# A change to a kernel

A Trainium2 kernel in raw Bass. Each change is traced through the code before it is run; then its result is given, and at the end why.

## The inputs

From the reference program:

~~~python
D_MODEL = 1024
BATCH = 1
SEQ = 512
DEPTH = 2
CHUNK = 64
N_MIXERS = 4
GROUP_W = D_MODEL // N_MIXERS
RET_HEADS = 4
RET_DIM = GROUP_W // RET_HEADS
SWA_Q_HEADS = 4
SWA_KV_HEADS = 2
SWA_DIM = GROUP_W // SWA_Q_HEADS
SWA_WINDOW = 128
SWA_PREV_CHUNKS = SWA_WINDOW // CHUNK - 1
MLA_HEADS = 4
MLA_NOPE = GROUP_W // MLA_HEADS
MLA_ROPE = MLA_NOPE // 2
MLA_V = GROUP_W // MLA_HEADS
MLA_Q_RANK = 3 * GROUP_W // 4
MLA_KV_RANK = GROUP_W // 2
QBLOCK = 128
S5_GROUP_CH = 16
S5_GROUPS = GROUP_W // S5_GROUP_CH
S5_STATE = 64
XA_HEADS = 4
XA_DIM = D_MODEL // XA_HEADS
MEM_TOKENS = 256
PEER_HEADS = 8
PEER_NKEYS = 128
PEER_EXPERTS = PEER_NKEYS * PEER_NKEYS
PEER_TOPK = 16
PEER_HALF = 128
PEER_BLOCK = 128
ROPE_THETA = 10000.0
EPS = 1e-6
NEG = -1e30
RET_COLS = 4 * RET_HEADS * RET_DIM
SWA_COLS = SWA_Q_HEADS * SWA_DIM + 2 * SWA_KV_HEADS * SWA_DIM
MLA_COLS = MLA_Q_RANK + MLA_KV_RANK + MLA_ROPE
S5_COLS = GROUP_W
N_IN = RET_COLS + SWA_COLS + MLA_COLS + S5_COLS
~~~

The reference program's inputs, by name, type and shape:

~~~text
x: float32 [1, 512, 1024]
mem: float32 [1, 256, 1024]
positions: int32 [1, 512]
g_mix: float32 [2, 1024]
w_in: float32 [2, 1024, 2144]
swa_sinks: float32 [2, 4]
swa_gq: float32 [2, 64]
swa_gk: float32 [2, 64]
mla_g_cq: float32 [2, 192]
mla_g_ckv: float32 [2, 128]
mla_w_uq: float32 [2, 192, 384]
mla_w_ukv: float32 [2, 128, 512]
mla_gq: float32 [2, 96]
mla_gk: float32 [2, 96]
s5_a_re: float32 [2, 16, 64]
s5_a_im: float32 [2, 16, 64]
s5_log_dt: float32 [2, 16]
s5_b_re: float32 [2, 16, 64, 16]
s5_b_im: float32 [2, 16, 64, 16]
s5_c_re: float32 [2, 16, 16, 64]
s5_c_im: float32 [2, 16, 16, 64]
s5_d: float32 [2, 256]
s5_w_glu: float32 [2, 256, 512]
g_out: float32 [2, 1024]
w_out: float32 [2, 1024, 1024]
g_xa: float32 [2, 1024]
g_mem: float32 [2, 1024]
xa_wq: float32 [2, 1024, 1024]
xa_wk: float32 [2, 1024, 1024]
xa_wv: float32 [2, 1024, 1024]
xa_wo: float32 [2, 1024, 1024]
xa_gq: float32 [2, 256]
xa_gk: float32 [2, 256]
g_ffn: float32 [2, 1024]
peer_wq: float32 [2, 1024, 2048]
peer_keys: float32 [2, 8, 2, 128, 128]
peer_u: float32 [2, 16384, 1024]
peer_v: float32 [2, 16384, 1024]
~~~

## The kernel

This version passes the check below. Parts that the changes do not touch are left out, as marked.

~~~python
import math
import numpy as np
import concourse.bass as bass
from concourse import mybir
from contextlib import ExitStack
F32 = mybir.dt.float32
I32 = mybir.dt.int32
U32 = mybir.dt.uint32
F32R = mybir.dt.float32r
ALU = mybir.AluOpType
ACT = mybir.ActivationFunctionType
AX = mybir.AxisListType
P = 128
DM = 1024
SEQ = 512
DEPTH = 2
CHUNK = 64
GW = 256
KT = DM // P
TT = SEQ // P
HD = 64
NH = 4
MEM = 256
MT = MEM // P
Q_RANK, KV_RANK, ROPE = 192, 128, 32
MD = HD + ROPE
XD = 256
PH, TOPK, NKEY = 8, 16, 128
EPS = 1e-6
NEG = -1e30
TWO_PI = 2 * math.pi
ALIGN = 256
# ... lines 33 to 35 left out
Z_TOK = 1888
GATE_GROUP = 4
Z_BLOCKS = [(0, 512), (512, 512), (1024, 512), (1536, 352)]
class Prepared:
    SIZE = TT * (Q_RANK + KV_RANK) + TT * 8 * HD + 2 * TT * 8 * (HD // 2)
    def __init__(self, store):
        self.xn = store[:, 0:TT * DM].rearrange("p (t d) -> p t d", t=TT)
        self.g = store[:, TT * DM:(TT + 1) * DM]
        at = 0
        def take(*shape):
            nonlocal at
            n = math.prod(shape)
            v = store[:, at:at + n]
            at += n
            return v
        self.lat = take(TT, Q_RANK + KV_RANK).rearrange("p (t d) -> p t d", t=TT)
        self.rot = take(TT, 8, HD).rearrange("p (t h d) -> p t h d", t=TT, h=8)
        self.t1, self.t2 = (take(TT, 8, HD // 2).rearrange("p (t h d) -> p t h d", t=TT, h=8) for n in range(2))
class Tally:
    def __init__(self):
        self.n = 0
    def one(self):
        self.n += 1
        return 1
# ... lines 60 to 64 left out
class Shared:
    def __init__(self, nc, i):
        self.nc, self.i = nc, i
        self.layer = None
    def at(self, name, ahead=0):
        v = self.i[name][bass.ds(self.layer + ahead, 1)]
        axes = " ".join("abcde"[:len(v.shape) - 1])
        rest = axes[2:]
        return v.rearrange(f"o {axes} -> (o a) {rest}") if rest else v.rearrange("o a -> (o a)")
# ... lines 74 to 115 left out
def norm_scalar(e, tiles, junk, ss, ms, squares_ready, to_root, rooted, loads=()):
# ... lines 117 to 127 left out
def norm_vector(e, done, tl, tiles, gains, xn, ss, ms, rs, squares_ready, to_root, rooted, rows_ready, loads=()):
    for t in range(len(tiles) + 1):
        if t < len(tiles):
            e.wait_ge(squares_ready, t + 1)
            e.tensor_scalar(ms[:, t:t + 1], ss[:, t:t + 1], 1.0 / DM, EPS, ALU.mult, ALU.add).then_inc(to_root, 1)
        if t:
# ... lines 134 to 137 left out
            e.wait_ge(rooted, t)
            e.reciprocal(rs[:, at], ms[:, at]).then_inc(done, tl.one())
# ... lines 140 to 163 stand in the diff
        e.wait_ge(freed[owners[n - 8]], owners[:n - 7].count(owners[n - 8]))
def transpose_job(e, dst, srcs, ident, pe_jobs):
    for k, s in enumerate(srcs):
# ... lines 167 to 180 left out
def tile_quarter(a, t, half):
# ... lines 182 to 190 stand in the diff
        self.loaded = sems[3:3 + self.RAW]
    def load(self, e):
        self.load_some(e, 0, KT * len(self.blocks))
    def load_some(self, e, lo, hi):
        for i in range(lo, hi):
            rows, col, width, _, _ = self.blocks[i // KT]
            if i >= self.RAW:
                e.wait_ge(self.split, i - self.RAW + 1)
            e.dma_start(self.raw[:, i % self.RAW, 0:width], rows[:, i % KT, col:col + width]).then_inc(self.loaded[i % self.RAW], 16)
    def round_first(self, e, pe_jobs):
        self.round_block(e, 0, pe_jobs, 0, self.SPLIT)
    def round_block(self, e, b, pe_jobs, lo=0, hi=KT):
# ... lines 203 to 218 left out
    def multiply(self, e, b, high, low, columns, owners, freed, pe_jobs, ready=None):
# ... lines 220 to 242 left out
class Unit:
    def __init__(self, scores, nk, scale, mask, sink, values, width, out, turned):
        self.scores, self.nk, self.scale, self.mask, self.sink = scores, nk, scale, mask, sink
        self.values, self.width, self.out, self.turned = values, width, out, turned
RING = 3
# ... lines 248 to 282 left out
def attend_vector(e, k, units, base, owners, done, tl, pe_jobs, vector_freed, s_ring, m, negm, sums, rsum, esink,
                  s_ready, p_ready, sink_ready):
    for s in range(len(units) + O_LAG):
        if s < len(units):
# ... lines 287 to 291 left out
            src, dst = k.bank[n % 8][:, 0:w], s_ring[:, s % RING, 0:w]
# ... lines 293 to 318 left out
def attend_scalar(e, k, units, base, pe_jobs, scalar_freed, s_ring, p_ring, pt_ring, negm, sums, esink,
                  s_ready, p_ready, sink_ready):
    for s in range(len(units) + T_LAG):
        if s < len(units):
# ... lines 323 to 329 left out
            e.activation(p_ring[:, s % RING, 0:w], s_ring[:, s % RING, 0:w], ACT.Exp, bias=negm[:, s:s + 1],
                         accum_out=sums[:, s:s + 1]).then_inc(p_ready, 1)
        old = s - T_LAG
        if old >= 0:
# ... lines 334 to 337 left out
            w = u.nk * P
# ... lines 339 to 345 stand in the diff
    freed = {"V": vector_freed, "A": scalar_freed}
    blocks = Z_BLOCKS + [(Z_TOK, GW)]
# ... lines 348 to 354 stand in the diff
                                                            ("are", "aim", "dt", "adt", "th", "red", "cred", "den", "nr", "t1", "t2"))
        nzr, nzi = (k.sb("s5_" + n, [P, 8], ctx=c, filled=False) for n in ("nzr", "nzi"))
        ti = k.sb("s5_ti", [P, 8], I32, ctx=c, filled=False)
        pw = k.sb("s5_pw", [P, 4, 8], ctx=c, filled=False)
        q1, q2 = (y[:, 2 * n:2 * n + 2, :, :].rearrange("p t m d -> p (t m) d") for n in range(2))
        with nc.Block() as block:
            @block.sync
            def _(e):
# ... lines 363 to 367 left out
                stream.load_some(e, stream.RAW, KT * len(blocks))
# ... lines 369 to 375 stand in the diff
                e.wait_ge(par_loaded, 48)
# ... lines 377 to 391 left out
            @block.vector
# ... lines 393 to 400 stand in the diff
                e.tensor_tensor(adt[:, :], are[:, :], dt[:, :], ALU.mult).then_inc(adt_ready, 1)
# ... lines 402 to 496 left out
def s5_scan(k, z, uT, y, s5, pre):
# ... lines 498 to 500 left out
    with ExitStack() as c:
# ... lines 502 to 510 left out
        with nc.Block() as block:
# ... lines 512 to 539 left out
            def _(e):
# ... lines 541 to 574 left out
                cc, ss = bcast(k.cos[:, :, :], 2, 8), bcast(k.sin[:, :, :], 2, 8)
# ... lines 576 to 605 left out
            def _(e):
                for t in range(TT):
                    e.activation(sig[:, t, 0:Q_RANK], z[:, t, C_CQ:C_CKV], ACT.Square, accum_out=lst[:, t:t + 1]).then_inc(lat_squared, 1)
                    e.activation(yg[:, t // 2, t % 2 * KV_RANK:(t % 2 + 1) * KV_RANK], z[:, t, C_CKV:C_KR], ACT.Square,
                                 accum_out=lst[:, TT + t:TT + t + 1]).then_inc(lat_squared, 1)
# ... lines 611 to 613 left out
                for t in range(TT):
                    e.activation(pre.lat[:, t, 0:Q_RANK], z[:, t, C_CQ:C_CKV], ACT.Copy, scale=lrs[:, t:t + 1]).then_inc(lat_made, 1)
                    e.activation(pre.lat[:, t, Q_RANK:], z[:, t, C_CKV:C_KR], ACT.Copy, scale=lrs[:, TT + t:TT + t + 1]).then_inc(lat_made, 1)
# ... lines 617 to 619 left out
                for t in range(TT):
# ... lines 621 to 632 stand in the diff
    widths = [SEQ - P * j for j in range(TT)]
    starts = [sum(widths[:j]) for j in range(TT)]
    NW, HALF = 6, ROPE // 2
    with ExitStack() as c:
        def sb(name, shape, dt=F32):
# ... lines 638 to 644 stand in the diff
        turned = sb("turned", [P, 2 * NH, SEQ])
        rT = mT = turned
# ... lines 647 to 653 stand in the diff
        qr = sb("qr", [P, TT, NW, HD])
# ... lines 655 to 684 left out
        def turn_heads(e, done, tl, x, turns):
            x1, x2 = x[:, :, :, HD:HD + HALF], x[:, :, :, HD + HALF:MD]
            cc, ss = (bcast(f[:, :, :].rearrange("p t (d two) -> p t d two", two=2)[:, :, :, 0], 2, NH) for f in (k.cos, k.sin))
# ... lines 688 to 692 left out
        with nc.Block() as block:
            @block.sync
            def _(e):
# ... lines 696 to 701 left out
                e.dma_start(wukv[:, :], k.at("mla_w_ukv")).then_inc(w_loaded, 16)
# ... lines 703 to 708 stand in the diff
                e.memset(turned[HD:P, :, :], 0.0).then_inc(zeroed, 1)
# ... lines 710 to 713 left out
                e.wait_ge(win_squared, 1)
# ... lines 715 to 729 left out
            def _(e):
                tl = Tally()
                done = vec
                def settle():
                    e.wait_ge(done, tl.n)
# ... lines 735 to 741 left out
                for n, (r, col) in enumerate(((P, 0), (HD, 1), (P, 0))):
                    e.wait_ge(pe_jobs, n + 1)
                    gain = (gcq if n < 2 else gckv)[0:r, col:col + 1]
# ... lines 745 to 797 left out
                e.tensor_reduce(var[:, :], sq[:, :, :], AX.X, ALU.add).then_inc(done, tl.one())
                settle()
                e.tensor_scalar(var[:, :], var[:, :], 1.0 / HD, EPS, ALU.mult, ALU.add).then_inc(to_root, 1)
                e.wait_ge(rooted, 3)
                e.reciprocal(rs[:, :], var[:, :]).then_inc(done, tl.one())
                settle()
                e.tensor_tensor(sq[:, :, :], cen[:, :, :], bcast(rs[:, :], 2, HD), ALU.mult).then_inc(done, tl.one())
# ... lines 805 to 812 stand in the diff
                        some = slice(column(kind, t, heads[0]), column(kind, t, heads[-1]) + 1)
# ... lines 814 to 844 left out
            def _(e):
# ... lines 846 to 856 left out
                for n in range(J_UP, J_RS):
                    e.wait_ge(pe_jobs, n + 1)
                    t = (n - J_UP) // 2
                    if (n - J_UP) % 2 == 0:
                        src = k.bank[n % 8][:, 0:NH * MD].rearrange("p (h d) -> p h d", h=NH)
                        e.activation(mq[:, t, :, :], src, ACT.Copy)
                        e.activation(kf[:, t, :, :], src, ACT.Square).then_inc(scalar_freed, 1)
                    else:
                        e.activation(kv[:, t, :], k.bank[n % 8][:, :], ACT.Copy)
                        src = k.bank[n % 8][:, :].rearrange("p (h two d) -> p h two d", two=2, h=NH)[:, :, 0, :]
# ... lines 867 to 906 left out
            def _(e):
# ... lines 908 to 945 left out
                for n in range(J_FULL, base):
# ... lines 947 to 950 left out
                    src = mq if h < NH else kf
# ... lines 952 to 995 left out
def mix_cross(k, y, memory, ffn_gain, ffn_stream):
    nc = k.nc
# ... lines 998 to 1003 stand in the diff
    freed = {"V": vector_freed, "A": scalar_freed}
    G = TT * 4
    def v_freed(n):
        return owners[:n + 1].count("V")
    def a_freed(n):
        return owners[:n + 1].count("A")
    with ExitStack() as c:
# ... lines 1011 to 1023 stand in the diff
        kT = flat[:, MT * DM:].rearrange("p (h a n) -> p h a n", h=NH, a=2)
        qT = xn[:, 0:TT, :].rearrange("p t (a n) -> p (t a) n", a=2)
        yn = xn[:, 0:TT, :].rearrange("p t (m d) -> p (t m) d", m=4)
# ... lines 1027 to 1037 left out
        turn = len(owners)
# ... lines 1039 to 1055 stand in the diff
                    e.dma_start(dst[:, :], k.at(name)).then_inc(gains_loaded, 16)
                stream.load_some(e, stream.RAW, KT * len(stream.blocks))
                e.dma_start(ffn_gain[:, :], k.at("g_ffn")).then_inc(k.ffn_gain_loaded, 16)
                ffn_stream.load_some(e, 0, ffn_stream.RAW)
            @block.gpsimd
            def _(e):
                e.wait_ge(stream.split, KT * O0)
# ... lines 1063 to 1066 left out
            def _(e):
                def y_squares(lo, hi):
                    for n in range(lo, hi):
                        e.activation(y_junk[:, n, :], yv[:, n, :], ACT.Square, accum_out=yss[:, n:n + 1]).then_inc(y_squared, 1)
                def copies(dst, first, some, half):
                    for t in some:
# ... lines 1073 to 1088 stand in the diff
                copies(k_tok, K_FIRST, range(MT), 0)
                stream.round_block(e, O0, pe_jobs, 0, stream.SPLIT)
                copies(k_tok, K_FIRST + MT, range(MT), 1)
# ... lines 1092 to 1095 left out
                e.activation(st[:, 16:24], st[:, 16:24], ACT.Sqrt).then_inc(head_rooted, 1)
# ... lines 1097 to 1118 left out
                e.activation(st[:, 0:16], st[:, 0:16], ACT.Sqrt).then_inc(head_rooted, 1)
# ... lines 1120 to 1123 left out
                for n in range(8):
                    high_part(e, turn + n, k, quarter(hh, n % 4, n // 4), pe_jobs, highs)
# ... lines 1126 to 1132 stand in the diff
                done = vec
# ... lines 1134 to 1140 left out
                def add_to_x(first, half):
                    for t in range(TT):
# ... lines 1143 to 1145 left out
                        e.tensor_tensor(xs, xs, k.bank[n % 8][:, :], ALU.add).then_inc(vector_freed, 1)
                def head_squares(tok, t, half, at):
                    e.wait_ge(done, tl.n)
                    some = tok[:, t, half * 512:(half + 1) * 512]
                    e.tensor_tensor(xn[:, TT, 0:512], some, some, ALU.mult).then_inc(done, tl.one())
                    e.wait_ge(done, tl.n)
                    e.tensor_reduce(st[:, at + NH * t + 2 * half:at + NH * t + 2 * half + 2],
                                    xn[:, TT, 0:512].rearrange("p (h d) -> p h d", h=2), AX.X, ALU.add).then_inc(done, tl.one())
# ... lines 1154 to 1160 stand in the diff
                                           op0=ALU.mult, op1=ALU.subtract).then_inc(mem_low, 1)
# ... lines 1162 to 1164 left out
                e.tensor_scalar(yms[:, :], yss[:, :], 1.0 / GW, EPS, ALU.mult, ALU.add).then_inc(y_to_root, 1)
                stream.low_block(e, K1, 3, 4)
                e.wait_ge(y_rooted, 1)
                e.reciprocal(yrs[:, :], yms[:, :]).then_inc(done, tl.one())
# ... lines 1169 to 1195 left out
                for half in range(2):
# ... lines 1197 to 1202 left out
                    for n in range(4):
                        e.wait_ge(pe_jobs, first + n + 1)
                        e.tensor_scalar(qT[:, 4 * half + n, :], k.bank[(first + n) % 8][:, :], gq[:, n % 2:n % 2 + 1], None, ALU.mult)\
                         .then_inc(vector_freed, 1)
                e.wait_ge(head_rooted, 2)
                e.reciprocal(qr[:, 0:NH * TT], st[:, 0:NH * TT]).then_inc(done, tl.one())
# ... lines 1209 to 1211 left out
                attend_vector(e, k, units, base, owners, done, tl, pe_jobs, vector_freed, s_ring, m, negm, sums, rsum,
                              esink, s_ready, p_ready, sink_ready)
# ... lines 1214 to 1219 stand in the diff
                    stream.multiply(e, b, high, low, False, owners, freed, pe_jobs, ready)
                def turned(first):
                    return {0: (vector_freed, v_freed(first + 3)), 4: (vector_freed, v_freed(first + 7))}
# ... lines 1223 to 1258 left out
                for n in range(8):
# ... lines 1260 to 1263 left out
                    e.wait_ge(vector_freed, v_freed(last))
# ... lines 1265 to 1269 left out
def ffn_blocks(k):
    wq = k.at("peer_wq").rearrange("(k p) n -> p k n", p=P)
# ... lines 1272 to 1278 stand in the diff
    owners = ["V"] * 8 + ["A"] * 32
    freed = {"V": vector_freed, "A": scalar_freed}
    HH = 2 * PH
# ... lines 1282 to 1289 stand in the diff
            @block.sync
            def _(e):
                stream.load_some(e, stream.RAW, KT * len(stream.blocks))
                e.dma_start(keys[:, :, :], k.at("peer_keys")).then_inc(k_loaded, 16)
# ... lines 1294 to 1297 left out
                    e.dma_start(scores[t], s_all[:, t, :, :]).then_inc(s_stored, 16)
# ... lines 1299 to 1305 stand in the diff
                for n in range(8, 40):
# ... lines 1307 to 1319 left out
                e.activation(k.pair[3][:, :], xn[:, 0, :], ACT.Copy).then_inc(h_kept, 1)
                e.wait_ge(h_kept, 1)
# ... lines 1322 to 1328 stand in the diff
            def _(e):
# ... lines 1330 to 1356 left out
def peer_experts(k, hh_, hl_, scores, gates, acts, ring):
    nc = k.nc
    HH = 2 * PH
    KK = PH * TOPK
    SET = 4
# ... lines 1362 to 1371 left out
    RING = 4
# ... lines 1373 to 1375 left out
    step, exped, vec, sel_ready, idx_ready, ramp_ready, held, turned, second_ready, oh_ready, g_done, staged, u_round, u_split, \
        a_done, gelu_done = k.sems[:16]
    s_loaded, u_loaded, stored, stored_first, a_stored = k.sems[16:18], k.sems[18:21], k.sems[21:23], k.sems[23:25], k.sems[25:29]
# ... lines 1379 to 1384 stand in the diff
        s_cur = sb("s", [P, HH, NKEY])
        best, best_i = sb("best", [P, HH, TOPK]), sb("best_i", [P, HH, TOPK], U32)
# ... lines 1387 to 1411 left out
        v_early = sb("v_early", [P, 4, DM], F32R)
        ah, al = (sb(n, [P, RING, DENSE], F32R) for n in ("ah", "al"))
        v_late = hh_[:, :, :, :].rearrange("p t k n -> p (t k n)").rearrange("p (x d) -> p x d", d=DM)
# ... lines 1415 to 1420 stand in the diff
        value_slot = [stages[:, 1, n * DM:(n + 1) * DM] for n in range(8)]
# ... lines 1422 to 1461 left out
        with nc.Block() as block:
# ... lines 1463 to 1539 left out
            def _(e):
# ... lines 1541 to 1606 left out
                with e.Fori(0, TURNS - 1) as turn:
                    for n in range(BODY):
                        chunk(turn, BODY + n)
# ... lines 1610 to 1617 stand in the diff
                    e.wait_ge(u_round, n - 1)
# ... lines 1619 to 1650 left out
            def _(e):
                tl = Tally()
                rows_done = Tally()
                def settle():
                    e.wait_ge(step, tl.n)
# ... lines 1656 to 1658 left out
                def dot(some=1):
                    for _ in range(some):
# ... lines 1661 to 1663 left out
                        e.tensor_tensor_reduce(out=slot, in0=slot, in1=h_own, scale=1.0, scalar=0.0, op0=ALU.mult, op1=ALU.add,
                                               accum_out=dots[:, j:j + 1]).then_inc(dotted, rows_done.one())
# ... lines 1666 to 1776 left out
                def spread(t):
                    e.wait_ge(turned, 3 * t)
                    keys = bcast(k.iota[:, :], 1, SET)
# ... lines 1780 to 1828 left out
                for n in range(AHEAD, NKEY):
# ... lines 1830 to 1832 left out
                    split_value(n)
# ... lines 1834 to 1843 stand in the diff
                    if lo == 0 and n >= 2:
# ... lines 1845 to 1861 left out
                for n in range(NKEY):
# ... lines 1863 to 1870 left out
                    for t in busy:
                        for part in range(KT // STEPS):
                            spread(t, (n - START[t]) * (KT // STEPS) + part)
                            experts(n, part * STEPS, (part + 1) * STEPS)
                def chunk(turn, n, begins, ends):
# ... lines 1876 to 1882 stand in the diff
                        if ends:
                            mm.then_inc(bank_done, 1)
                    if not ends:
# ... lines 1886 to 1895 left out
def trunk(nc, i, out, scratch, debug=None):
    outer = ExitStack()
    with outer:
        k = Shared(nc, i)
        def sb(name, shape, dt=F32, ctx=outer, filled=True, side="left"):
            if ctx is not outer:
                name = f"{name}{k.layer}"
            v = ctx.enter_context(nc.sbuf_tensor(name, shape, dt, side=side))
            rest = -(-math.prod(shape[1:]) // 8) * 32 % ALIGN
            if filled and rest:
                ctx.enter_context(nc.sbuf_tensor(name + "_pad", [P, (ALIGN - rest) // 4], F32, side=side))
            return v
# ... lines 1908 to 1927 stand in the diff
            pos = sb("pos", [P, TT], I32, c)
# ... lines 1929 to 1932 left out
            mem, memn, junk = (sb(n, [P, MT, DM], F32, c) for n in ("mem", "memn", "mem_junk"))
# ... lines 1934 to 1939 stand in the diff
                    e.dma_start(pos[:, :], i["positions"]).then_inc(loaded, 16)
                    e.dma_start(inv[:, :], i["c_inv"]).then_inc(loaded, 16)
                    e.dma_start(mem[:, :, :], i["mem"][0].rearrange("(t p) d -> p t d", p=P)).then_inc(mem_loaded, 16)
                    e.dma_start(k.ident[:, :], i["c_ident"]).then_inc(loaded, 16)
                    e.dma_start(k.iota[:, :], i["c_iota"]).then_inc(loaded, 16)
                    e.dma_start(k.x_sb[:, :, :], i["x"][0].rearrange("(t p) d -> p t d", p=P)).then_inc(x_loaded, 16)
                    e.dma_start(k.mix_gain, k.at("g_mix")).then_inc(k.mix_gain_loaded, 16)
# ... lines 1947 to 1951 left out
                def _(e):
# ... lines 1953 to 1957 left out
                    e.wait_ge(vec, tl.n)
# ... lines 1959 to 1961 left out
                    e.wait_ge(squares_ready, MT)
                    e.tensor_scalar(ms[:, :], ss[:, :], 1.0 / DM, EPS, ALU.mult, ALU.add).then_inc(to_root, 1)
                    e.wait_ge(rooted, 1)
                    e.reciprocal(rs[:, :], ms[:, :]).then_inc(vec, tl.one())
# ... lines 1966 to 1971 stand in the diff
                        t, half = n // 2, n % 2
                        e.wait_ge(rows_ready, t + 1)
# ... lines 1974 to 1976 left out
                def _(e):
                    e.wait_ge(mem_loaded, 16)
                    for t in range(MT):
                        e.activation(junk[:, t, :], mem[:, t, :], ACT.Square, accum_out=ss[:, t:t + 1]).then_inc(squares_ready, 1)
                    e.wait_ge(to_root, 1)
                    e.activation(ms[:, :], ms[:, :], ACT.Sqrt).then_inc(rooted, 1)
# ... lines 1983 to 1985 left out
                    for n in range(4):
# ... lines 1987 to 1993 stand in the diff
                return
            with nc.Block() as block:
                @block.sync
                def _(e):
                    e.dma_start(debug[n][bass.ds(k.layer, 1)].rearrange("o (t p) d -> p (o t) d", p=P), k.x_sb[:, :, :]).then_inc(k.sems[0], 16)
                    e.wait_ge(k.sems[0], 16)
            k.section_ends()
        for layer in range(DEPTH):
            k.layer = layer
            with ExitStack() as c:
# ... lines 2004 to 2006 left out
                pre = Prepared(sb("pre", [P, Prepared.SIZE], F32, z_context))
                with ExitStack() as c2:
                    s5 = Shared(nc, i)
                    uT = sb("uT", [P, 2, SEQ], F32, c2)
                    s5.E = sb("s5_E", [P, 2, 8, SEQ], F32, c2)
                    s5.b, s5.cc = (sb("s5_" + n, [P, 2, 8, P], F32, c2) for n in ("b", "cc"))
                    s5.cz = sb("s5_cz", [P, 3, 8, P], F32, c2)
# ... lines 2014 to 2020 stand in the diff
                ffn_stream = Stream(k, "p_w", ffn_context, k.ffn_stream, ffn_blocks(k), side="right")
                mix_cross(k, y, scratch["memory"], ffn_gain, ffn_stream)
            dump(0)
            with ExitStack() as c:
                hh_, hl_ = (sb(n, [P, TT, KT, P], F32R, c) for n in ("h_high", "h_low"))
# ... lines 2026 to 2031 stand in the diff
            def _(e):
                stored = k.sems[0]
                e.dma_start(out[0].rearrange("(t p) d -> p t d", p=P), k.x_sb[:, :, :]).then_inc(stored, 16)
# ... lines 2035 to 2099 left out
~~~

## The check

Each version is built for the chip and then run in the instruction-level simulator with its race detector on. The run must end, and the outputs must be finite and agree with the reference within bounds. A version can fail by a data race, a semaphore race, a deadlock, NaN or inf, wrong values, a read of memory that it has not written, or a refusal by the build. The simulator fills memory that was never written with NaN and refuses most reads of bytes that still belong to an earlier tile. The race detector takes semaphore waits and drains, with what follows from them, as order. Queue order serves between TensorE's matmuls and transposes, except in the row-tile case below; on another engine it does not order a compute instruction's write after an earlier compute instruction's read, whatever the distance. It also counts as data races, when nothing orders them, two engines on one PSUM bank and 32-partition quadrant, reads included; two matmuls from different row tiles of one tiling mode into one bank and quadrant; and two Pool instructions in which different Q7 cores both read or both write the same 16 partitions, the cores being counted from each operand's start partition. A wait on an engine's compute instruction covers its earlier compute instructions. Most reads of SBUF or PSUM bytes last written under another tensor's name are refused, padding included.

## Change 1, to the kernel above

~~~diff
--- before.py
+++ after.py
@@ -140,24 +140,28 @@
             e.wait_ge(done, tl.n)
             e.scalar_tensor_tensor(out=xn[:, t - 1, :], in0=tiles[t - 1], scalar=rs[:, at], in1=gains[t - 1],
                                    op0=ALU.mult, op1=ALU.mult).then_inc(rows_ready, 1)
-def squares_ahead(e, tiles, junk, ss, waits, squared):
-    for t, tile in enumerate(tiles):
+def squares_of_half(e, k, half, junk, waits, squared):
+    for t in range(TT):
         e.wait_ge(*waits[t])
-        if t:
-            e.wait_ge(squared, t)
-        e.activation(junk, tile, ACT.Square, accum_out=ss[:, t:t + 1]).then_inc(squared, 1)
-def root_all(e, ms, to_root, rooted):
+        if half or t:
+            e.wait_ge(squared, TT * half + t)
+        e.activation(junk, k.x_sb[:, t, half * 512:(half + 1) * 512], ACT.Square,
+                     accum_out=k.ss[:, TT * half + t:TT * half + t + 1]).then_inc(squared, 1)
+def root_of_squares(e, k, to_root, rooted):
     e.wait_ge(to_root, 1)
-    e.activation(ms[:, 0:TT], ms[:, 0:TT], ACT.Sqrt).then_inc(rooted, 1)
-def norm_rows(e, done, tl, tiles, gain, xn, ss, ms, rs, squared, to_root, rooted, gain_loaded, rows_ready):
-    e.wait_ge(squared, TT)
-    e.tensor_scalar(ms[:, 0:TT], ss[:, 0:TT], 1.0 / DM, EPS, ALU.mult, ALU.add).then_inc(to_root, 1)
+    e.activation(k.ms[:, 0:TT], k.ms[:, 0:TT], ACT.Sqrt).then_inc(rooted, 1)
+def inverse_root(e, k, done, tl, squared, to_root, rooted):
+    e.wait_ge(squared, 2 * TT)
+    e.tensor_tensor(k.ms[:, TT:2 * TT], k.ss[:, 0:TT], k.ss[:, TT:2 * TT], ALU.add).then_inc(done, tl.one())
+    e.wait_ge(done, tl.n)
+    e.tensor_scalar(k.ms[:, 0:TT], k.ms[:, TT:2 * TT], 1.0 / DM, EPS, ALU.mult, ALU.add).then_inc(to_root, 1)
     e.wait_ge(rooted, 1)
-    e.reciprocal(rs[:, 0:TT], ms[:, 0:TT]).then_inc(done, tl.one())
+    e.reciprocal(k.rs[:, 0:TT], k.ms[:, 0:TT]).then_inc(done, tl.one())
     e.wait_ge(done, tl.n)
+def norm_rows(e, k, gain, xn, gain_loaded, rows_ready):
     e.wait_ge(gain_loaded, 16)
     for t in range(TT):
-        e.scalar_tensor_tensor(out=xn[:, t, :], in0=tiles[t], scalar=rs[:, t:t + 1], in1=gain,
+        e.scalar_tensor_tensor(out=xn[:, t, :], in0=k.x_sb[:, t, :], scalar=k.rs[:, t:t + 1], in1=gain,
                                op0=ALU.mult, op1=ALU.mult).then_inc(rows_ready, 1)
 def bank_free(e, n, owners, freed):
     if n >= 8:
@@ -182,9 +186,9 @@
     return a[:, t, half * 4:half * 4 + 4, :]
 class Stream:
     RAW, SPLIT = 4, 4
-    def __init__(self, k, name, ctx, sems, blocks, side="left"):
+    def __init__(self, k, name, ctx, sems, blocks, side="left", raw=None):
         self.k, self.blocks = k, blocks
-        self.raw = k.sb(name + "_raw", [P, self.RAW, 512], ctx=ctx, side=side)
+        self.raw = k.sb(name + "_raw", [P, self.RAW, 512], ctx=ctx, side=side) if raw is None else raw
         self.high = k.sb(name + "_high", [P, self.SPLIT, 512], F32R, ctx=ctx, side=side)
         self.low = k.sb(name + "_low", [P, self.SPLIT, 512], F32R, ctx=ctx, side=side)
         self.rounded, self.split, self.used = sems[0:3]
@@ -339,7 +343,7 @@
             e.activation(pt_ring[:, old % RING, 0:w], k.bank[n % 8][:, 0:w], ACT.Copy).then_inc(scalar_freed, 1)
 def projection(k, z, y, uT, s5, pre):
     nc, i = k.nc, k.i
-    unused, to_root, rooted, rows_ready, pe_jobs, vector_freed, scalar_freed, unused_too, \
+    unused, unused_1, unused_2, rows_ready, pe_jobs, vector_freed, scalar_freed, unused_3, \
         par_loaded, vec, dt_ready, exp_ready, adt_ready, angle_ready, sine_ready, unit_ready, highs = k.sems[:17]
     cb_loaded = k.sems[25]
     owners = ["V"] * 8 + ["A"] * 18
@@ -348,7 +352,6 @@
     with ExitStack() as c:
         xn = pre.xn
         hh, hl = (k.sb(n, [P, KT, SEQ], F32R, ctx=c) for n in ("m_hh", "m_hl"))
-        ms, rs = (k.sb(n, [P, 8], ctx=c) for n in ("ms", "rs"))
         w_in = k.at("w_in").rearrange("(k p) n -> p k n", p=P)
         stream = Stream(k, "m_w", c, k.sems[18:25], [(w_in, col, n, 8 + 4 * b, 4 if b < 4 else 2) for b, (col, n) in enumerate(blocks)])
         are, aim, dt, adt, th, red, cred, den, nr, t1, t2 = (k.sb("s5_" + n, [P, 8], ctx=c, filled=False) for n in
@@ -369,7 +372,6 @@
                 e.wait_ge(cb_loaded, 32)
             @block.scalar
             def _(e):
-                root_all(e, ms, to_root, rooted)
                 stream.round_first(e, pe_jobs)
                 for n in range(8):
                     high_part(e, n, k, quarter(hh, n % 4, n // 4), pe_jobs, highs)
@@ -393,8 +395,7 @@
             def _(e):
                 tl = Tally()
                 done = vec
-                norm_rows(e, done, tl, [k.x_sb[:, t, :] for t in range(TT)], k.mix_gain, xn, k.ss, ms, rs,
-                          k.mix_squared, to_root, rooted, k.mix_gain_loaded, rows_ready)
+                norm_rows(e, k, k.mix_gain, xn, k.mix_gain_loaded, rows_ready)
                 for n in range(8):
                     low_part(e, n, k, quarter(hh, n % 4, n // 4), quarter(hl, n % 4, n // 4), highs, n + 1, vector_freed)
                 e.wait_ge(dt_ready, 1)
@@ -621,12 +622,12 @@
                     e.wait_ge(pe_jobs, 16 + t + 1)
                     e.activation(sig[:, t, :], k.bank[t][:, GW:2 * GW], ACT.Sigmoid).then_inc(sig_ready, 1)
         k.section_ends()
-def mixers(k, z, y, pre):
+def mixers(k, z, y, pre, memory):
     nc = k.nc
     p_loaded, w_loaded, m_loaded, pe_jobs, vec, vector_freed, scalar_freed, to_root, rooted, squares_made, \
         win_ready, q_ready, keys_ready, silu_ready, zeroed, masks_rounded, scored, limited, raised, flipped, copied, \
         weighed, divided, sink_ready, sink_raised, \
-        pool, win_turned, win_squared = k.sems[:28]
+        pool, win_turned, win_squared, retained = k.sems[:29]
     J_LAT, J_RT, J_UP, J_RS, J_WIN, J_RV, J_FULL, base = 0, 3, 11, 19, 35, 41, 45, 53
     owners = ["V"] * 3 + ["A"] * 16 + ["V"] * 16 + ["A"] * 18
     freed = {"V": vector_freed, "A": scalar_freed}
@@ -638,7 +639,7 @@
             return k.sb("a_" + name, shape, dt, ctx=c, filled=False)
         gw, gq, gk = sb("gw", [P, NW * HD]), sb("gq", [P, MD]), sb("gk", [P, MD])
         gcq, gckv, sinks = sb("gcq", [P, 2]), sb("gckv", [P, 1]), sb("sinks", [P, NH])
-        mask_w, mask_m, mask_r = sb("mask_w", [P, 2 * P]), sb("mask_m", [P, P]), sb("mask_r", [P, NH, SEQ])
+        mask_w, mask_m, mask_r = sb("mask_w", [P, 2 * P]), sb("mask_m", [P, P]), k.cross_front[:, :].rearrange("p (h n) -> p h n", h=NH)
         ident_r, mask_wr, mask_mr = sb("ident_r", [P, P], F32R), sb("mask_wr", [P, 2 * P], F32R), sb("mask_mr", [P, P], F32R)
         wuq, wukv = sb("wuq", [P, 2, NH * MD]), sb("wukv", [P, 512])
         lat, rot, t1, t2 = pre.lat, pre.rot, pre.t1, pre.t2
@@ -647,7 +648,8 @@
         shared = sb("shared", [P, NH * sum(widths)])
         sm = shared[:, :].rearrange("p (h w) -> p h w", h=NH)
         p_ring, pt_ring = (shared[:, n * RING * SEQ:(n + 1) * RING * SEQ].rearrange("p (r w) -> p r w", r=RING) for n in range(2))
-        o, cen, sq = (sb(n, [P, TT * NH, HD]) for n in ("o", "cen", "sq"))
+        o = sb("o", [P, TT * NH, HD])
+        cen, sq = (k.cross_mem[:, n * DM:(n + 1) * DM].rearrange("p (t d) -> p t d", d=HD) for n in range(2))
         sg = sb("sg", [P, TT, GW])
         mu, var, rs = (sb(n, [P, TT * NH]) for n in ("mu", "var", "rs"))
         qk = sb("qk", [P, TT, NW, HD])
@@ -703,6 +705,13 @@
                 e.dma_start(mask_r[:, :, :], k.i["c_ret"]).then_inc(m_loaded, 16)
                 e.dma_start(mask_w[:, :], k.i["c_window"]).then_inc(m_loaded, 16)
                 e.dma_start(mask_m[:, :], k.i["c_causal"][:, SEQ - P:SEQ]).then_inc(m_loaded, 16)
+                e.dma_start(k.cross_gain[:, :], k.at("g_mem")).then_inc(k.cross_mem_loaded, 16)
+                e.wait_ge(vector_freed, 3 + 16)
+                wk = k.at("xa_wk").rearrange("(k p) n -> p k n", p=P)
+                for q in range(Stream.RAW):
+                    e.dma_start(k.cross_front[:, q * 512:(q + 1) * 512], wk[:, q, 0:512]).then_inc(k.cross_loaded[q], 16)
+                e.wait_ge(retained, 1)
+                e.dma_start(k.cross_mem.rearrange("p (k n) -> p k n", k=KT), memory).then_inc(k.cross_mem_loaded, 16)
             @block.gpsimd
             def _(e):
                 tl = Tally()
@@ -805,8 +814,7 @@
                 settle()
                 e.wait_ge(silu_ready, 1)
                 e.tensor_tensor(y[:, :, 0, :], sq[:, :, :].rearrange("p (t h) d -> p t (h d)", t=TT), sg[:, :, :],
-                                ALU.mult).then_inc(done, tl.one())
-                settle()
+                                ALU.mult).then_inc(retained, 1)
                 for p in range(len(pieces) + O_LAG):
                     if p < len(pieces):
                         kind, t, lo, nk, heads = pieces[p]
@@ -998,6 +1006,7 @@
     g_loaded, gains_loaded, mem_loaded, mem_high, mem_low, y_squared, y_to_root, y_rooted, y_rows, \
         x_squared, x_to_root, x_rooted, x_rows, pe_jobs, vector_freed, scalar_freed, vec, highs, \
         s_ready, p_ready, sink_ready, head_root, head_rooted, heads_ready = k.sems[:24]
+    f_squared, f_to_root, f_rooted, f_warmed = k.sems[31:35]
     K_FIRST, Y_FIRST, MIX, K_HEADS, V_FIRST, X_FIRST, Q_FIRST, Q_HEADS, V_SECOND, Q_LATER, base = \
         0, 4, 12, 16, 24, 26, 34, 42, 46, 48, 52
     owners = ["A"] * 4 + ["V"] * 8 + ["V"] * 4 + ["V"] * 4 + ["V"] * 4 + ["A"] * 2 + ["V"] * 8 + ["A"] * 8 + ["V"] * 4 + ["A"] * 2 + ["V"] * 4
@@ -1011,13 +1020,13 @@
         def sb(name, shape, dt=F32):
             return k.sb("x_" + name, shape, dt, ctx=c)
         mh, ml = sb("mh", [P, KT, MEM], F32R), sb("ml", [P, KT, MEM], F32R)
-        go, g, gq, gk, gm = sb("go", [P, DM]), sb("g", [P, DM]), sb("gq", [P, 2]), sb("gk", [P, 2]), sb("gm", [P, KT])
+        go, g, gq, gk, gm = sb("go", [P, DM]), sb("g", [P, DM]), sb("gq", [P, 2]), sb("gk", [P, 2]), k.cross_gain
         xn = sb("xn", [P, TT + 1, DM])
         hh, hl = sb("hh", [P, KT, SEQ], F32R), sb("hl", [P, KT, SEQ], F32R)
         yss, yms, yrs = sb("yss", [P, G]), sb("yms", [P, G]), sb("yrs", [P, G])
         ss, ms, rs = sb("ss", [P, 8]), sb("ms", [P, 8]), sb("rs", [P, 8])
         q_tok = sb("q", [P, TT, DM])
-        k_tok = sb("k", [P, MT, DM])
+        k_tok = k.cross_mem.rearrange("p (t d) -> p t d", t=MT)
         mem = k_tok[:, :, :].rearrange("p t (a n) -> p (t a) n", n=MEM)
         flat = y[:, :, :, :].rearrange("p t m d -> p (t m d)")
         v_tok = flat[:, 0:MT * DM].rearrange("p (t d) -> p t d", t=MT)
@@ -1039,17 +1048,15 @@
         owners = owners + ["V"] * 16
         src = [k.x_sb[:, t, :] for t in range(TT)]
         K0, K1, O0, O1, V0, Q0, Q1, V1, W0, W1 = range(10)
-        stream = Stream(k, "x_w", c, k.sems[24:31],
+        stream = Stream(k, "x_w", c, k.sems[24:27] + k.cross_loaded,
                         [(k.at(name).rearrange("(k p) n -> p k n", p=P), half * 512, 512, first, jobs) for name, half, first, jobs in (
                             ("xa_wk", 0, K_FIRST, MT), ("xa_wk", 1, K_FIRST + MT, MT), ("w_out", 0, MIX, TT), ("w_out", 1, MIX + 8, TT),
                             ("xa_wv", 0, V_FIRST, MT), ("xa_wq", 0, Q_FIRST, TT), ("xa_wq", 1, Q_FIRST + TT, TT), ("xa_wv", 1, V_SECOND, MT),
-                            ("xa_wo", 0, turn + 8, TT), ("xa_wo", 1, turn + 12, TT))])
+                            ("xa_wo", 0, turn + 8, TT), ("xa_wo", 1, turn + 12, TT))],
+                        raw=k.cross_front[:, 0:Stream.RAW * 512].rearrange("p (r n) -> p r n", r=Stream.RAW))
         with nc.Block() as block:
             @block.sync
             def _(e):
-                e.dma_start(gm[:, :], k.at("g_mem")).then_inc(mem_loaded, 16)
-                e.dma_start(mem[:, :, :], memory).then_inc(mem_loaded, 16)
-                stream.load_some(e, 0, stream.RAW)
                 e.dma_start(go[:, :], k.at("g_out")).then_inc(g_loaded, 16)
                 e.dma_start(g[:, :], k.at("g_xa")).then_inc(g_loaded, 16)
                 for name, dst in (("xa_gq", gq), ("xa_gk", gk)):
@@ -1073,16 +1080,14 @@
                         n = first + t
                         e.wait_ge(pe_jobs, n + 1)
                         e.activation(dst[:, t, half * 512:(half + 1) * 512], k.bank[n % 8][:, :], ACT.Copy).then_inc(scalar_freed, 1)
-                y_squares(0, 6)
-                e.wait_ge(mem_loaded, 32)
+                e.wait_ge(k.cross_mem_loaded, 32)
                 for q in range(KT):
                     e.activation(mh[:, q, :], mem[:, q, :], ACT.Copy, scale=gm[:, q:q + 1]).then_inc(mem_high, 1)
                     stream.round_block(e, K0, pe_jobs, q, q + 1)
-                    y_squares(6 + q, 7 + q)
+                    y_squares(q, q + 1)
                 for q in range(4):
                     stream.round_block(e, K1, pe_jobs, q, q + 1)
-                    if q < 2:
-                        y_squares(14 + q, 15 + q)
+                    y_squares(8 + 2 * q, 10 + 2 * q)
                 e.wait_ge(y_to_root, 1)
                 e.activation(yms[:, :], yms[:, :], ACT.Sqrt).then_inc(y_rooted, 1)
                 stream.round_block(e, K1, pe_jobs, 4)
@@ -1126,7 +1131,12 @@
                 stream.round_block(e, W0, pe_jobs, stream.SPLIT)
                 stream.round_block(e, W1, pe_jobs)
                 ffn_stream.round_block(e, 0, pe_jobs, 0, ffn_stream.SPLIT)
-                squares_ahead(e, src, flat[:, 0:DM], k.ss, [(vector_freed, v_freed(turn + 12 + t)) for t in range(TT)], k.ffn_squared)
+                for half in range(2):
+                    squares_of_half(e, k, half, flat[:, 0:512], [(vector_freed, v_freed(turn + 8 + 4 * half + t)) for t in range(TT)], f_squared)
+                    if half == 0:
+                        e.wait_ge(f_squared, TT)
+                        e.activation(k.ms[:, 0:TT], k.ss[:, 0:TT], ACT.Sqrt).then_inc(f_warmed, 1)
+                root_of_squares(e, k, f_to_root, f_rooted)
             @block.vector
             def _(e):
                 tl = Tally()
@@ -1154,7 +1164,7 @@
                 def head_means(some):
                     e.wait_ge(done, tl.n)
                     e.tensor_scalar(st[:, some], st[:, some], 1.0 / XD, EPS, ALU.mult, ALU.add).then_inc(head_root, 1)
-                e.wait_ge(mem_loaded, 32)
+                e.wait_ge(k.cross_mem_loaded, 32)
                 for q in range(KT):
                     e.wait_ge(mem_high, q + 1)
                     e.scalar_tensor_tensor(out=ml[:, q, :], in0=mem[:, q, :], scalar=gm[:, q:q + 1], in1=mh[:, q, :].bitcast(F32),
@@ -1214,6 +1224,8 @@
                 lows(turn, 16)
                 add_to_x(turn + 8, 0)
                 add_to_x(turn + 12, 1)
+                e.wait_ge(f_warmed, 1)
+                inverse_root(e, k, done, tl, f_squared, f_to_root, f_rooted)
             @block.tensor
             def _(e):
                 def dense(b, high, low, ready=None):
@@ -1272,7 +1284,7 @@
     return [(wq, b * 512, 512, 8 + 4 * b, 4) for b in range(4)]
 def peer_scores(k, hh_, hl_, scores, ring, g, stream):
     nc = k.nc
-    unused, k_loaded, unused_too, to_root, rooted, rows_ready, pe_jobs, vector_freed, scalar_freed, vec, \
+    unused, k_loaded, unused_1, unused_2, unused_3, rows_ready, pe_jobs, vector_freed, scalar_freed, vec, \
         highs, s_stored = k.sems[:12]
     u_rounded, u_low, u_loaded, h_kept = k.sems[19], k.sems[20], k.sems[21:23], k.sems[23]
     u, uh, ul = ring
@@ -1282,8 +1294,7 @@
     with ExitStack() as c:
         s_all = k.sb("p_s", [P, TT, 2 * PH, NKEY], ctx=c)
         xn = k.sb("p_xn", [P, TT, DM], ctx=c)
-        ms, rs = (k.sb(n, [P, 8], ctx=c) for n in ("p_ms", "p_rs"))
-        keys = k.sb("p_keys", [P, HH, NKEY], ctx=c)
+        keys = k.cross_front[:, 0:HH * NKEY].rearrange("p (h n) -> p h n", h=HH)
         qT = k.sb("p_qT", [P, HH, SEQ], ctx=c)
         src = [k.x_sb[:, t, :] for t in range(TT)]
         with nc.Block() as block:
@@ -1299,7 +1310,6 @@
                 e.wait_ge(s_stored, 16 * TT)
             @block.scalar
             def _(e):
-                root_all(e, ms, to_root, rooted)
                 for n in range(8):
                     high_part(e, n, k, tile_quarter(hh_, n % 4, n // 4), pe_jobs, highs)
                 stream.round_block(e, 0, pe_jobs, stream.SPLIT)
@@ -1322,7 +1332,7 @@
             @block.vector
             def _(e):
                 tl = Tally()
-                norm_rows(e, vec, tl, src, g[:, :], xn, k.ss, ms, rs, k.ffn_squared, to_root, rooted, k.ffn_gain_loaded, rows_ready)
+                norm_rows(e, k, g[:, :], xn, k.ffn_gain_loaded, rows_ready)
                 for n in range(8):
                     low_part(e, n, k, tile_quarter(hh_, n % 4, n // 4), tile_quarter(hl_, n % 4, n // 4), highs, n + 1, vector_freed)
             @block.gpsimd
@@ -1379,6 +1389,7 @@
     dotted, raised, weighed, added, chunk_done, bank_done, v_round, v_split, gated, act_round, act_split, base_loaded = k.sems[29:41]
     v_loaded, act_loaded, g_loaded = k.sems[41:45], k.sems[45:49], k.sems[49:51]
     row_got, value_got = k.sems[53:59], k.sems[59:67]
+    x_squared, x_to_root, x_rooted, x_warmed = k.sems[67:71]
     with ExitStack() as c:
         def sb(name, shape, dt=F32):
             return k.sb("t_" + name, shape, dt, ctx=c)
@@ -1415,6 +1426,7 @@
         vh, vl = ([store[:, 2 * part + n, :] for store in (v_early, v_late) for n in range(2)] for part in range(2))
         vt = k.at("peer_v").rearrange("(a c) d -> a c d", c=NKEY)
         tiles = [(t, half) for t in range(1, TT) for half in range(2)]
+        last_tiles = [(t, half) for half in range(2) for t in range(1, TT)]
         ut = k.at("peer_u")
         u_rows, v_rows = (k.i[n].rearrange("l e d -> (l e) d") for n in ("peer_rows", "peer_v"))
         row_slot = [rows[:, n, :] for n in range(6)]
@@ -1610,8 +1622,13 @@
                 if k.layer + 1 < DEPTH:
                     for slot in range(A_SLOTS):
                         e.wait_ge(a_stored[slot], 16 * (NKEY // A_SLOTS))
-                    squares_ahead(e, [k.x_sb[:, t, :] for t in range(TT)], act[:, :, :].rearrange("p a n -> p (a n)")[:, 0:DM], k.ss,
-                                  [(gated, NKEY + 1 + 2 * t) for t in range(TT)], k.mix_squared)
+                    junk = act[:, :, :].rearrange("p a n -> p (a n)")[:, 0:512]
+                    for half in range(2):
+                        squares_of_half(e, k, half, junk, [(gated, NKEY + 1 + (TT - 1) * half + t) for t in range(TT)], x_squared)
+                        if half == 0:
+                            e.wait_ge(x_squared, TT)
+                            e.activation(k.ms[:, 0:TT], k.ss[:, 0:TT], ACT.Sqrt).then_inc(x_warmed, 1)
+                    root_of_squares(e, k, x_to_root, x_rooted)
             @block.gpsimd
             def _(e):
                 def split_u(n):
@@ -1834,10 +1851,13 @@
                     add_value(n)
                 e.wait_ge(added, KK)
                 e.tensor_tensor(k.x_sb[:, 0, :], k.x_sb[:, 0, :], own_sum, ALU.add).then_inc(gated, 1)
-                for n, (t, half) in enumerate(tiles):
+                for n, (t, half) in enumerate(last_tiles):
                     e.wait_ge(bank_done, n + 1)
                     xs = k.x_sb[:, t, half * 512:(half + 1) * 512]
                     e.tensor_tensor(xs, xs, k.bank[2 * t + half][:, :], ALU.add).then_inc(gated, 1)
+                if k.layer + 1 < DEPTH:
+                    e.wait_ge(x_warmed, 1)
+                    inverse_root(e, k, step, tl, x_squared, x_to_root, x_rooted)
             @block.tensor
             def _(e):
                 def experts(n, lo, hi):
@@ -1876,7 +1896,7 @@
                     s = n % RING
                     e.wait_ge(act_split, turn * BODY + n + 1)
                     e.wait_ge(v_split, turn * BODY + n + 1)
-                    for t, half in tiles:
+                    for t, half in last_tiles if ends else tiles:
                         for m, (l, r) in enumerate(((ah, vh), (ah, vl), (al, vh))):
                             mm = e.matmul(k.bank[2 * t + half][:, :], l[:, s, (t - 1) * P:t * P], r[s][:, half * 512:(half + 1) * 512],
                                           start=(begins and m == 0), stop=(ends and m == 2))
@@ -1908,20 +1928,23 @@
         k.sb = sb
         k.pair = [outer.enter_context(nc.psum_tensor(f"pair{n}", [P, 1024], F32)) for n in range(4)]
         k.bank = [k.pair[n // 2][:, n % 2 * 512:(n % 2 + 1) * 512] for n in range(8)]
-        k.mix_gain_loaded, k.mix_squared = (outer.enter_context(nc.semaphore(n)) for n in ("mix_gain_loaded", "mix_squared"))
+        k.mix_gain_loaded = outer.enter_context(nc.semaphore("mix_gain_loaded"))
         k.sems = [outer.enter_context(nc.semaphore(f"s{n}")) for n in range(72)]
-        k.ffn_gain_loaded, k.ffn_squared = (outer.enter_context(nc.semaphore(n)) for n in ("ffn_gain_loaded", "ffn_squared"))
+        k.ffn_gain_loaded = outer.enter_context(nc.semaphore("ffn_gain_loaded"))
         k.ffn_stream = [outer.enter_context(nc.semaphore(f"ffn_stream{n}")) for n in range(7)]
+        k.cross_loaded = [outer.enter_context(nc.semaphore(f"cross_loaded{n}")) for n in range(Stream.RAW)]
+        k.cross_mem_loaded = outer.enter_context(nc.semaphore("cross_mem_loaded"))
         k.all_sems = range(k.sems[0].num, k.sems[-1].num + 1)
         k.sems_and_mix = range(k.mix_gain_loaded.num, k.sems[-1].num + 1)
-        k.sems_and_ffn = range(k.sems[0].num, k.ffn_stream[-1].num + 1)
+        k.sems_and_ffn = range(k.sems[0].num, k.cross_mem_loaded.num + 1)
         k.x_sb = sb("x_sb", [P, TT, DM])
         k.ident = sb("ident", [P, P])
         k.iota = sb("iota", [P, P])
         k.cos = sb("cos", [P, TT, HD // 2])
         k.sin = sb("sin", [P, TT, HD // 2])
         front = sb("front", [P, TT * DM])
-        k.ss = sb("ss", [P, 8])
+        norms = sb("norms", [P, 3, 2 * TT])
+        k.ss, k.ms, k.rs = (norms[:, n, :] for n in range(3))
         k.mix_gain = front[:, GATE_GROUP * (SEQ - P):GATE_GROUP * (SEQ - P) + DM]
         k.layer = 0
         with ExitStack() as c:
@@ -1934,6 +1957,7 @@
             memT = sb("memT", [P, KT, MEM], F32, c)
             ss, ms, rs = (sb("mem_" + n, [P, MT], F32, c) for n in ("ss", "ms", "rs"))
             loaded, vec, angles, sines, x_loaded, mem_loaded, squares_ready, to_root, rooted, rows_ready, pe_jobs, copied, stored = k.sems[0:13]
+            x_squared, x_to_root, x_rooted = k.sems[13:16]
             with nc.Block() as block:
                 @block.sync
                 def _(e):
@@ -1966,6 +1990,7 @@
                     e.wait_ge(vec, tl.n)
                     for t in range(MT):
                         e.tensor_scalar(memn[:, t, :], mem[:, t, :], rs[:, t:t + 1], None, ALU.mult).then_inc(rows_ready, 1)
+                    inverse_root(e, k, vec, tl, x_squared, x_to_root, x_rooted)
                 @block.tensor
                 def _(e):
                     for n in range(4):
@@ -1987,7 +2012,9 @@
                         e.wait_ge(pe_jobs, n + 1)
                         e.activation(quarter(memT, n // 2, n % 2), k.bank[n][:, :].rearrange("p (k t) -> p k t", k=4), ACT.Copy)\
                          .then_inc(copied, 1)
-                    squares_ahead(e, [k.x_sb[:, t, :] for t in range(TT)], front[:, 0:DM], k.ss, [(x_loaded, 16)] * TT, k.mix_squared)
+                    for half in range(2):
+                        squares_of_half(e, k, half, front[:, 0:512], [(x_loaded, 16)] * TT, x_squared)
+                    root_of_squares(e, k, x_to_root, x_rooted)
             k.section_ends()
         def dump(n):
             if debug is None:
@@ -2014,7 +2041,11 @@
                     s5.mag, s5.cs, s5.sn, s5.zr, s5.zi = (sb("s5_" + n, [P, 8], F32, c2) for n in ("mag", "cs", "sn", "zr", "zi"))
                     projection(k, z, y, uT, s5, pre)
                     s5_scan(k, z, uT, y, s5, pre)
-                mixers(k, z, y, pre)
+                cross_context = ExitStack()
+                k.cross_gain = sb("x_gm", [P, KT], F32, cross_context, side="right")
+                k.cross_front = sb("x_front", [P, NH * SEQ], F32, cross_context, side="right")
+                k.cross_mem = sb("x_mem", [P, MT * DM], F32, cross_context, side="right")
+                mixers(k, z, y, pre, scratch["memory"])
                 z_context.close()
                 ffn_context = ExitStack()
                 ffn_gain = sb("p_g", [P, DM], F32, ffn_context, side="right")
@@ -2026,6 +2057,7 @@
                 ring = [front[:, 0:3 * KT * P].rearrange("p (r k n) -> p r k n", r=3, k=KT)] + [sb(n, [P, 2, KT, P], F32R, c) for n in ("t_uh", "t_ul")]
                 peer_scores(k, hh_, hl_, scratch["scores"], ring, ffn_gain, ffn_stream)
                 ffn_context.close()
+                cross_context.close()
                 peer_experts(k, hh_, hl_, scratch["scores"], scratch["gates"], scratch["acts"], ring)
         with nc.Block() as block:
             @block.sync
~~~

### Trace

1. Inventory, in diff order.
- Norm helpers: squares taken per 512-column half into `k.ss[:, 0:8]`; the sum, root and inverse use `k.ms` and `k.rs`; `norm_rows` only scales.
- `Stream`: optional `raw`.
- `projection`: norm semaphores and `ms, rs` dropped.
- `mixers`: `retained`; `mask_r` on `k.cross_front`; `cen, sq` on `k.cross_mem`; next section's DMAs issued here; one `settle()` gone.
- `mix_cross`: `f_*` semaphores, views of the carried buffers, first loads removed, `y_squares` respread, squares per half, inverse root.
- `peer_scores`: `keys` on `cross_front`.
- `peer_experts`: `x_*` semaphores, `last_tiles`.
- `trunk`: new semaphores, `norms`, right-side buffers, set-up inverse root.

2. Square helper. Could the shared junk be written twice unordered? Half 0, t=0 has no `squared` wait; t=1 waits 1; half 1, t=0 waits 4; the last waits 7. Eight increments result, and `inverse_root` waits `2 * TT` = 8. Each accumulator column 0..7 is written once, and by these waits the junk chain is ordered.

3. Root chain. The warming activation waits for `f_squared` 4, reads `k.ss[:, 0:4]` and writes `k.ms[:, 0:4]`. Vector later writes the same four columns through `tensor_scalar`. `e.wait_ge(f_warmed, 1)` precedes it. The sum goes to `k.ms[:, 4:8]`, is waited on through `done`, then `to_root`, Sqrt, `rooted`, reciprocal, and a final `done` wait. The Trainium skill's VectorE page warns that a same-engine read after write needs a semaphore; each such pair has one. The second ACT write follows the warming one through Vector. Set-up uses `x_squared` without warming and has no second writer of `ms` before the root.

4. Does `k.rs` reach its reader? Set-up writes it before `projection` of layer 0, `mix_cross` before `peer_scores`, and `peer_experts` (if `k.layer + 1 < DEPTH`) before layer 1. Each crosses a Block end. `norms` is an outer tensor: 24 floats, 96 bytes plus 160 of padding, the same 256 as the old `ss`.

5. Semaphore unpacking. `projection`: 8 names on the first line plus 9 gives 17. `peer_scores`: 12. `mixers`: 28 plus `retained` gives 29. `k.sems[24:27] + k.cross_loaded` is 7, so `sems[3:7]` are the four cross ones. `f_*` take 31..34, freed by the shorter slice; `x_*` in experts take 67..70 after `value_got` 59..66, with 72 existing. Closed for the printed uses.

6. `mask_r` overwritten early? `cross_front` is NH*SEQ = 2048 floats, the four weight pieces of 512. The DMA waits `vector_freed` 19. Owners are V×3, A×16, V×16, so job 34, the last before J_WIN = 35, is the 19th Vector release. Printed names place the mask in the retention scores J_RS 19..34; their body is left out. The wait covers exactly those jobs.

7. `cen, sq`: 1024 floats each fill the 2048 of `cross_mem`. The memory DMA waits `retained` 1, incremented by the instruction reading `sq` into `y[:, :, 0, :]`. Earlier Vector uses are covered by that completion. Later users would sit in left-out lines; none is printed. `m_loaded` and the last sync waits precede these DMAs, so nothing queues behind them.

8. Removed `settle()`. Does a later Vector write hit `sq`, `sg` or `y` slice 0? `tl` no longer counts that instruction, so totals agree with increments. The next work is the attention pieces, whose printed buffers are others. The section end closes the `y` write.

9. Carried semaphores. `all_sems` is s0..s71, `sems_and_mix` ends there too, and cross ones lie after `ffn_stream`, cleared only with `sems_and_ffn`. The body of `section_ends` and some of its calls are left out; the first-stage ffn loads already need that range to survive until after `mix_cross`. `cross_mem_loaded` gets 16+16 and only 32 is waited. `cross_loaded[q]` gets 16 where `load_some(0, RAW)` gave it; the next load in slot 0, i=4, waits `split` 1. `cross_mem` shape [P, 8, 256] matches `mem`, then becomes `k_tok` as before.

10. `y_squares`: q 0..7 gives 0..7; K1 q 0..3 gives 8-9, 10-11, 12-13, 14-15: sixteen. Could Vector wait for y squares while ACT waits for Vector? Rounding K1 piece 3 is stream piece 11: its raw slot needs `split` 8, its high slot piece 7 used. Both concern K0: Vector issues its low parts before it waits for the y squares, and TensorE's K0 matmuls free the high slot. No cycle.

11. Squares in `mix_cross`. Half 0, t=0 waits `v_freed(turn+8)`, t=3 `turn+11`; half 1 waits `turn+12`..`turn+15`, matching `add_to_x(turn + 8, 0)` and `(turn + 12, 1)`. The junk `flat[:, 0:512]` overlays `v_tok`, now four jobs earlier. Vector's release of turn+8 follows `pe_jobs` for it, and matmuls complete in program order per the Trainium skill's TensorE page, so the attention reads of values are over. Vector's `f_warmed` wait stands after all adds: no deadlock.

12. Experts tail. `last_tiles` = (1,0),(2,0),(3,0),(1,1),(2,1),(3,1), used by both the final matmuls and Vector, so `bank_done` n+1 names the right bank. `gated`: x row 0 at NKEY+1. Half 0, t=1 waits NKEY+2, t=3 NKEY+4; half 1, t=0 NKEY+4, t=1 NKEY+5, t=3 NKEY+7. Each equals the add of its half. `step` with `tl` matches `settle`.

13. `keys` takes 16*128 = 2048 floats, all of `cross_front`, loaded after the cross section; its last writer has the same tensor name.

14. Space in `peer_scores`, bytes: outer 16384+16384+2048+256 = 35072; h_high/low 32768; uh/ul 16384; p_g and ffn stream 4096+24576 = 28672; cross 256+8192+8192 = 16640; s_all 32768; xn 16384; qT 32768. Sum 211456 against about 208 KiB: about 1,400 left. In `mixers` the moved buffers balance and the growth is 256 bytes; that total cannot be formed from the printed lines. Closing order `ffn_context`, `cross_context` is last-in first-out on the right side.

15. `k.cross_mem.rearrange(...)` is called on the tensor without a slice, unlike the other views. Whether the handle takes it is builder behaviour that no line here refutes.

16. Weighing: no fault followed to a failure. The riskiest new access is the memory DMA over `cen`/`sq`, closed by `e.wait_ge(retained, 1)`; next are the space margin of about 1,400 bytes and unseen uses of `sq`. The forecast is a pass.

Verdict before the run: it passes the check (chance of passing: 77 in 100).

### Result

The version passed the check. It also gave the right result on a Trainium2 chip.

## Why change 1 passed

A near version failed with a data race:

~~~text
RaceCondition: Single-core race (core 0)
READ(norms) without proper synchronization with prior op WRITE(norms) which is Activation instruction #410, but this READ is only synchronized with Activation instructions through #409.
Prior Instruction I-3580 : ACT Activation wait:S[s31]>=3 out=[dt.float32@front_set:[[4096, 128], [1, 512]], dt.float32@norms_set+3:[[24, 128], [1, 1]]] in=[dt.float32@x_sb_set+3072:[[4096, 128], [1, 512]], 0, 1, 0] func=ActivationFunctionType.Square  update:S[s31]++1
Current Instruction I-3581 : ACT Activation out=[dt.float32@norms_set+8:[[24, 128], [1, 4]]] in=[dt.float32@norms_set:[[24, 128], [1, 4]], 0, 1, 0] func=ActivationFunctionType.Sqrt  update:S[s34]++1
~~~

From that version to this one:

~~~diff
--- before.py
+++ after.py
@@ -1135,4 +1135,5 @@
                     squares_of_half(e, k, half, flat[:, 0:512], [(vector_freed, v_freed(turn + 8 + 4 * half + t)) for t in range(TT)], f_squared)
                     if half == 0:
+                        e.wait_ge(f_squared, TT)
                         e.activation(k.ms[:, 0:TT], k.ss[:, 0:TT], ACT.Sqrt).then_inc(f_warmed, 1)
                 root_of_squares(e, k, f_to_root, f_rooted)
@@ -1626,4 +1627,5 @@
                         squares_of_half(e, k, half, junk, [(gated, NKEY + 1 + (TT - 1) * half + t) for t in range(TT)], x_squared)
                         if half == 0:
+                            e.wait_ge(x_squared, TT)
                             e.activation(k.ms[:, 0:TT], k.ss[:, 0:TT], ACT.Sqrt).then_inc(x_warmed, 1)
                     root_of_squares(e, k, x_to_root, x_rooted)
~~~

The easiest place to break is the added warming activation. It follows `squares_of_half` on ScalarE and reads `k.ss[:, 0:TT]`, whose four columns are the accumulator outputs of the four squares just issued. Inside the helper each square waits only for the ones before it, so the fourth is issued after `squared` 3 and nothing there waits for the fourth itself. `e.wait_ge(f_squared, TT)` supplies that, with 4.

The near version lacks this line. Its message names the pair: I-3580, a Square with `wait:S[s31]>=3` that writes `norms_set+3`, and I-3581, a Sqrt with no wait that reads four values of `norms_set`. `s31` is `f_squared` and `s34` is `f_warmed`. ScalarE was known to be synchronized only through #409, one short of #410.

The deciding rule comes from the check and the message: program order on ScalarE does not order this read after that write. The Trainium skill's VectorE page agrees, since it measured a ScalarE accumulator output read stale by the next operation.

`e.wait_ge(x_squared, TT)` does the same in `peer_experts`; that site failing alone is not run. The warmed values are discarded: Vector waits for `f_warmed` and then rewrites `k.ms[:, 0:4]`. A stale read would therefore likely not reach an output (not run).

The trace in hindsight. The forecast was right. Step 3 decided it: it has the warming activation wait for `f_squared` 4 before reading `k.ss[:, 0:4]`, and it keeps Vector's rewrite of `k.ms` behind `f_warmed`. Step 16 ranked the memory DMA over `cen` and `sq` as riskiest, while the near version broke at the warming read.

Step 5 is false in one place: "`f_*` take 31..34, freed by the shorter slice". The old slice `k.sems[24:31]` ended at 30, so 31..34 already lay outside it; the shorter slice gives up 27..30. Step 12's "Each equals the add of its half" is also loose: half 1, t=0 waits NKEY+4, the add of (3,0), while row 0's only add is NKEY+1, so that wait is later than needed and harmless.

Steps 6, 7, 8, 9 and 10 rested partly on left-out lines. The pass settles step 15, that `k.cross_mem.rearrange` builds, and finds no race in the tested build at the accesses those steps left open.

To carry over. When a change adds an instruction that reads accumulator outputs of the squares just issued on the same ScalarE queue, check that a wait that covers the last square (here for 4) or an explicit drain stands before it, since the chain inside the loop stops one short (3).
